# A change to a kernel

A Trainium2 kernel in Tile. Each change is traced through the code before it is run; then its result is given, and at the end why.

## The inputs

From the reference program:

~~~python
D_MODEL = 1024
BATCH = 1
SEQ = 1024
DEPTH = 2
D_INNER = 2 * D_MODEL
D_MLSTM = D_INNER // 2
D_RET = D_INNER - D_MLSTM
N_HEADS_MLSTM = 4
N_HEADS_RET = 4
HD_M = D_MLSTM // N_HEADS_MLSTM
HD_R = D_RET // N_HEADS_RET
CONV_K = 4
CHUNK = 64
EPS = 1e-6
ROPE_BASE = 10000.0
D_IN_PROJ = 5 * D_MLSTM + 2 * N_HEADS_MLSTM + 4 * D_RET
kernel_name = 'hybrid_mlstm_retention_parallel_heads'
_drawn_inputs = setup_inputs
def setup_inputs(seed: int = 0) -> dict:
    key = jax.random.key(seed)
    ks = jax.random.split(key, 16)
    f32 = jnp.float32
    x = jax.random.normal(ks[0], (BATCH, SEQ, D_MODEL), f32)
    c = jax.random.normal(ks[1], (BATCH, D_MODEL), f32)
    offset = jax.random.randint(ks[2], (BATCH, 1), 0, 4096, dtype=jnp.int32)
    positions = offset + jnp.arange(SEQ, dtype=jnp.int32)[None, :]
    w_ada = jax.random.normal(ks[3], (DEPTH, D_MODEL, 3 * D_MODEL), f32) * (0.5 * D_MODEL ** -0.5)
    b_ada = jax.random.normal(ks[4], (DEPTH, 3 * D_MODEL), f32) * 0.02
    norm_g = 1.0 + 0.02 * jax.random.normal(ks[5], (DEPTH, D_MODEL), f32)
    w_in = jax.random.normal(ks[6], (DEPTH, D_MODEL, D_IN_PROJ), f32) * (D_MODEL ** -0.5)
    conv_w = jax.random.normal(ks[7], (DEPTH, CONV_K, 2 * D_MLSTM), f32) * (CONV_K ** -0.5)
    conv_b = jax.random.normal(ks[8], (DEPTH, 2 * D_MLSTM), f32) * 0.02
    b_igate = jax.random.normal(ks[9], (DEPTH, N_HEADS_MLSTM), f32) * 0.1
    b_fgate = (jnp.linspace(3.0, 6.0, N_HEADS_MLSTM, dtype=f32)[None, :]
               + 0.1 * jax.random.normal(ks[10], (DEPTH, N_HEADS_MLSTM), f32))
    gn_m = 1.0 + 0.02 * jax.random.normal(ks[11], (DEPTH, D_MLSTM), f32)
    gn_r = 1.0 + 0.02 * jax.random.normal(ks[12], (DEPTH, D_RET), f32)
    w_out = jax.random.normal(ks[13], (DEPTH, D_INNER, D_MODEL), f32) * (D_INNER ** -0.5)
    final_g = 1.0 + 0.02 * jax.random.normal(ks[14], (D_MODEL,), f32)
    return {'x': x, 'c': c, 'positions': positions, 'w_ada': w_ada, 'b_ada': b_ada,
            'norm_g': norm_g, 'w_in': w_in, 'conv_w': conv_w, 'conv_b': conv_b,
            'b_igate': b_igate, 'b_fgate': b_fgate, 'gn_m': gn_m, 'gn_r': gn_r,
            'w_out': w_out, 'final_g': final_g}
def setup_inputs(seed=0):
    import zlib
    import numpy as np
    out = dict(_drawn_inputs(seed))
    spreads = {}
    factors = {'norm_g': 6.316,
     'conv_b': 64.0,
     'b_igate': 200.0,
     'gn_m': 22.254,
     'gn_r': 8.0,
     'final_g': 24.489}
    for name, (base, spread) in spreads.items():
        noise = np.random.default_rng([zlib.crc32(name.encode()), seed]).standard_normal(out[name].shape)
        drawn = base * np.exp(spread * noise) if base else spread * noise
        out[name] = __import__('jax').numpy.asarray(drawn.astype(out[name].dtype))
    for name, factor in factors.items():
        out[name] = (out[name] * factor).astype(out[name].dtype)
    return out
~~~

## The kernel

This version passes the check below. Parts that the changes do not touch are left out, as marked.

~~~python
import math
from contextlib import ExitStack
import numpy as np
import concourse.bass as bass
import concourse.tile as tile
from concourse import mybir
from concourse.masks import make_identity
from concourse._compat import with_exitstack
F32 = mybir.dt.float32
F32R = mybir.dt.float32r
I32 = mybir.dt.int32
AF = mybir.ActivationFunctionType
ALU = mybir.AluOpType
PSUM = bass.MemoryType.PSUM
DRAM = bass.MemoryType.DRAM
P = 128
D = 1024
T = 1024
DEPTH = 2
HD = 256
NH = 4
KT = D // P
HALF = 512
CH = 256
NCH = T // CH
EPS = 1e-6
OFF_MQ, OFF_MK, OFF_MV, OFF_MO, OFF_MZ, OFF_I = 0, 1024, 2048, 3072, 4096, 5120
OFF_RQ, OFF_RK, OFF_RV, OFF_RZ = 5128, 6152, 7176, 8200
MAG_Q = 1.5 * 2.0 ** 17
MAG_I = 1.5 * 2.0 ** 23
BIG = 1e30
GAMMA = [1.0 - 2.0 ** (-5.0 - h) for h in range(NH)]
C_FREQ = 0
C_GS = 1
C_EPS = 9
N_CONST = 17
def shape_constants():
    c = np.zeros((P, N_CONST), np.float32)
    step = np.arange(128, dtype=np.float32) * (np.float32(1.0) / np.float32(127.0))
    c[:, C_FREQ] = np.float32(1.0) / (10000.0 ** step.astype(np.float64)).astype(np.float32)
    p = np.arange(P, dtype=np.float64)
    for h in range(NH):
        for tt in range(2):
            c[:, C_GS + 2 * h + tt] = GAMMA[h] ** (-(p + 128 * tt))
            c[:, C_EPS + 2 * h + tt] = EPS * 256.0 * GAMMA[h] ** (-2.0 * (p + 128 * tt))
    return c
def two_pi_split():
    c = 1.0 / (2.0 * math.pi)
    def top(v):
        m, e = math.frexp(v)
        return math.ldexp(round(m * 4096.0) / 4096.0, e)
    c1 = top(c)
    c2 = top(c - c1)
    return c1, c2, float(np.float32(c - c1 - c2))
@with_exitstack
def tile_hybrid_trunk(ctx, tc, x, c, positions, w_ada, b_ada, norm_g, w_in, conv_w, conv_b,
                      b_igate, b_fgate, gn_m, gn_r, w_out, final_g, consts, out):
    nc = tc.nc
    V, A, G, PE, Q = nc.vector, nc.scalar, nc.gpsimd, nc.tensor, nc.sync
    x = x[0]
    out = out[0]
    cst = ctx.enter_context(tc.tile_pool(name="cst", bufs=1))
    big = ctx.enter_context(tc.tile_pool(name="big", bufs=59))
    wrk = ctx.enter_context(tc.tile_pool(name="wrk", bufs=2))
    dpool = ctx.enter_context(tc.tile_pool(name="dram", bufs=1, space=DRAM))
    pp = ctx.enter_context(tc.tile_pool(name="pp", bufs=4, space=PSUM))
    pa = ctx.enter_context(tc.tile_pool(name="pa", bufs=4, space=PSUM))
    uid = [0]
    def nm(s):
        uid[0] += 1
        return f"{s}_{uid[0]}"
    def bt(dt=F32, n=512):
        return big.tile([P, n], dt, tag="b", name=nm("b"))
    def wt(tag, n, bufs, dt=F32):
        return wrk.tile([P, n], dt, tag=tag, bufs=bufs, name=nm(tag))
    def ps_a():
        return pa.tile([P, 512], F32, tag="a", name=nm("pa"))
    def ps_p():
        return pp.tile([P, 512], F32, tag="p", name=nm("pp"))
    def f(ap):
        return ap.bitcast(F32)
    clock = [0]
    pending = []
    def launch(gen, delay=0):
        uid[0] += 1
        pending.append([clock[0] + delay, uid[0], gen])
    def tick():
        clock[0] += 1
        while True:
            due = [p for p in pending if p[0] <= clock[0]]
            if not due:
                return
            p = min(due, key=lambda q: (q[0], q[1]))
            try:
                p[0] = clock[0] + next(p[2])
            except StopIteration:
                pending.remove(p)
    def drain():
        while pending:
            tick()
    def run_units(gen):
        for _ in gen:
            tick()
    def mm3(o, lt, rt, start, stop):
        PE.matmul(o, lt[0], rt[0], start=start, stop=False)
        PE.matmul(o, lt[0], rt[1], start=False, stop=False)
        PE.matmul(o, lt[1], rt[0], start=False, stop=stop)
    ident = cst.tile([P, P], F32, tag="ident", name="ident")
    make_identity(nc, ident)
    ones = cst.tile([P, P], F32, tag="ones", name="ones")
    V.memset(ones, 1.0)
    mhalf = cst.tile([P, 4], F32, tag="mhalf", name="mhalf")
    V.memset(mhalf, -0.5)
    rmask = cst.tile([P, 384], F32, tag="rmask", name="rmask")
# ... lines 115 to 117 left out
    kc = cst.tile([P, N_CONST], F32, tag="kc", name="kc")
    Q.dma_start(kc, consts)
    xdr = [dpool.tile([P, D], F32, name=f"xdr{i}") for i in range(8)]
    ndr = [[[dpool.tile([8, 32, HALF], F32, name=f"ndr{l}_{h}_{i}") for i in range(2)] for h in range(8)]
           for l in range(DEPTH)]
    gdr = [[[[dpool.tile([P, HALF], F32, name=f"gdr{l}_{h}_{m}_{i}") for i in range(2)] for m in range(2)]
            for h in range(8)] for l in range(DEPTH)]
    kdr = [[[dpool.tile([HD, HALF], F32, name=f"kdr{l}_{h}_{i}") for i in range(2)] for h in range(8)]
           for l in range(DEPTH)]
    mdr = [dpool.tile([NH, T], F32, name=f"mdr{l}") for l in range(DEPTH)]
    cols = [None, None]
    gsh = [cst.tile([P, 2, KT], F32, tag=f"gsh{l}", name=f"gsh{l}") for l in range(DEPTH)]
    def load_cols_raw(l, q):
        rows = wt("rows", P, 2)
        q.dma_start(rows[0:8, :], norm_g[l].rearrange("(r c) -> r c", c=P))
        q.dma_start(rows[8:24, :], conv_b[l].rearrange("(r c) -> r c", c=P))
        q.dma_start(rows[24:88, :], conv_w[l].rearrange("t (r c) -> (t r) c", c=P))
        q.dma_start(rows[88:96, :], gn_m[l].rearrange("(r c) -> r c", c=P))
        q.dma_start(rows[96:104, :], gn_r[l].rearrange("(r c) -> r c", c=P))
        q.dma_start(rows[104:128, :], b_ada[l].rearrange("(r c) -> r c", c=P))
        bg = cst.tile([P, 1], F32, tag=f"bg{l}", name=f"bg{l}")
        q.dma_start(bg[0:4, :], b_fgate[l].unsqueeze(1))
        q.dma_start(bg[32:36, :], b_igate[l].unsqueeze(1))
        return rows, bg
    def load_cols(l, rb):
        rows, bg = rb
        pt = ps_a()
        PE.transpose(pt[:, 0:P], rows, ident)
        cl = cst.tile([P, P], F32, tag=f"cols{l}", name=f"cols{l}")
        V.tensor_copy(cl, pt[:, 0:P])
        V.tensor_scalar(cl[:, 88:96], cl[:, 88:96], 0.25, None, ALU.mult)
        V.tensor_scalar(cl[:, 96:104], cl[:, 96:104], 0.5, None, ALU.mult)
        cols[l] = (cl, bg)
    def gn_col(l, h, ct):
        return cols[l][0][:, 88 + 2 * h + ct:89 + 2 * h + ct]
    cact = cst.tile([P, KT], F32, tag="cact", name="cact")
    cth = cst.tile([P, KT], F32, tag="cth", name="cth")
    def load_cact(crow):
        pt = ps_a()
        PE.transpose(pt[:, 0:8], crow[0:8, :], ident[0:8, 0:8])
        A.activation(cth, pt[:, 0:8], AF.Tanh, scale=0.5)
        V.scalar_tensor_tensor(cact, cth, 1.0, pt[:, 0:8], ALU.add, ALU.mult)
        V.tensor_scalar(cact, cact, 0.5, None, ALU.mult)
    def finish_gsh(l, k, n, psh, psc):
        cl = cols[l][0]
        V.tensor_tensor(gsh[l][:, 1, k:k + n], psh, cl[:, 104 + k:104 + k + n], ALU.add)
        t1 = wt("sm1", 4, 2)[:, 0:n]
        V.scalar_tensor_tensor(t1, psc, 1.0, cl[:, 112 + k:112 + k + n], ALU.add, ALU.add)
        V.tensor_tensor(gsh[l][:, 0, k:k + n], t1, cl[:, k:k + n], ALU.mult)
    def ada_load(l, g):
        raws = []
        for part in range(4):
            for which in range(2):
                raw = bt().rearrange("p (a b) -> p a b", a=2)
                Q.dma_start(raw, w_ada[l, part * 256:(part + 1) * 256, which * D + g * 256:which * D + (g + 1) * 256]
                            .rearrange("(a p) b -> p a b", p=P))
                raws.append(raw)
        return raws
    def ada_products(raws, g, pad):
        for part in range(4):
            for which in range(2):
                for a in range(2):
                    for i in range(2):
                        o = g * 32 + (which * 2 + i) * 8 + part * 2 + a
                        PE.matmul(pad[:, o:o + 1], raws[part * 2 + which][:, a, i * P:(i + 1) * P],
                                  cact[:, part * 2 + a:part * 2 + a + 1], start=True, stop=True)
    def ada_finish(g, pad):
        t4 = wt("sm4", 4, 2)
        V.tensor_reduce(t4, pad[:, g * 32:(g + 1) * 32].rearrange("p (c k) -> p c k", k=8), mybir.AxisListType.X,
                        ALU.add)
        finish_gsh(0, 2 * g, 2, t4[:, 0:2], t4[:, 2:4])
# ... lines 189 to 203 left out
    def ada_columns_later(l):
        for half in range(2):
            accs = []
            for which in range(2):
                yield from ada_rows(l, which * D + half * 512, accs)
            pt = ps_a()
            for which in range(2):
                for i in range(4):
                    PE.matmul(pt[:, which * 4 + i:which * 4 + i + 1], accs[which][:, i * P:(i + 1) * P], ones[:, 0:1],
                              start=True, stop=True)
            finish_gsh(l, half * 4, 4, pt[:, 0:4], pt[:, 4:8])
            yield 1
    def gate_rows(l, res):
        for half in range(2):
# ... lines 218 to 228 left out
    def norm_scale(xt, sst, act_rows=()):
        for tt in range(4):
            for cc in range(2):
                if tt in act_rows:
                    A.activation(xt[tt][cc], xt[tt][cc], AF.Copy, scale=sst[tt])
                else:
                    V.tensor_scalar(xt[tt][cc], xt[tt][cc], sst[tt], None, ALU.mult)
    def norm_transpose(xt, k):
        pt = ps_a()
        for tt in range(4):
            PE.transpose(pt[:, tt * P:(tt + 1) * P], xt[tt][k // 4][:, (k % 4) * P:(k % 4 + 1) * P], ident)
        return pt
    def norm_split(l, pt, hT, half, k, on_act=False):
        hf = wt("acc", 512, 4)
        if on_act:
            A.activation(hf, pt, AF.Identity, scale=gsh[l][:, 0, k:k + 1], bias=gsh[l][:, 1, k:k + 1])
        else:
            V.tensor_scalar(hf, pt, gsh[l][:, 0, k:k + 1], gsh[l][:, 1, k:k + 1], ALU.mult, ALU.add)
        hH, hL = bt(F32R), bt(F32R)
        A.copy(hH, hf)
        G.tensor_tensor(hL, hf, f(hH), ALU.subtract)
        hT[k][half] = (hH, hL)
    def load_w_raw(src, c0, n):
        kk = 512 // n
        raws = []
        for p in range(KT // kk):
            raw = wt("raw", 512, 3)
            Q.dma_start(raw.rearrange("p (a b) -> p a b", a=kk),
                        src[p * kk * P:(p + 1) * kk * P, c0:c0 + n].rearrange("(a p) b -> p a b", p=P))
            raws.append(raw)
            yield raw
    def split_w(raw, n):
        wH, wL = wt("wH", 512, 5, F32R), wt("wL", 512, 5, F32R)
        split_to((wH, wL), raw)
        return [(wH[:, a * n:(a + 1) * n], wL[:, a * n:(a + 1) * n]) for a in range(512 // n)]
    def load_w(src, c0, n):
        res = []
        for raw in load_w_raw(src, c0, n):
            res += split_w(raw, n)
        return res
    def half_block(pt, w, hT, half, k0, k1):
        for k in range(k0, k1):
            mm3(pt, w[k], hT[k][half], k == 0, k == KT - 1)
    def proj_units(w, hT, evac):
        for half in range(2):
            pt = ps_p()
            for k0 in (0, 4):
                half_block(pt, w, hT, half, k0, k0 + 4)
                if k0:
                    evac(half, pt)
                yield
    rdr = [[dpool.tile([P, HALF], F32, name=f"rdr{i}{j}") for i in range(2)] for j in range(2)]
# ... lines 281 to 349 left out
        for half in range(2):
# ... lines 351 to 355 left out
    def gate_chain(l, pgs, gt):
        bg = cols[l][1]
        COL = wt("COL", 8 * 16, 1)
# ... lines 359 to 361 left out
        for half in range(2):
# ... lines 363 to 371 left out
        for half in range(2):
# ... lines 373 to 376 left out
        for half in range(2):
# ... lines 378 to 388 left out
            V.tensor_tensor(lir[0:4], lir[0:4], liq[0:4], ALU.subtract)
            T4, uh, mx = bt(), bt(), bt()
            G.memset(T4, 0.0)
            V.tensor_tensor(uh[0:4], liq[0:4], bq[0:4], ALU.subtract)
            V.tensor_copy(T4[0:4], uh[0:4])
            V.tensor_tensor(T4[32:36], lir[0:4], br[0:4], ALU.subtract)
            V.tensor_tensor_scan(mx[0:4], on4[0:4], uh[0:4], prev.get("mx", 0.0), ALU.mult, ALU.max)
            Q.dma_start(mdr[l][:, half * HALF:(half + 1) * HALF], mx[0:4])
            V.tensor_copy(T4[64:68], mx[0:4])
            V.tensor_tensor(uh[0:4], bq[0:4], mx[0:4], ALU.add)
            V.tensor_tensor(T4[96:100], uh[0:4], br[0:4], ALU.add)
            prev = {"bq": bq[0:4, 511:512], "br": br[0:4, 511:512], "mx": mx[0:4, 511:512]}
            T4s.append(T4)
        yield 12
        for half in range(2):
            T4 = T4s[half]
            pt = ps_a()
            for i in range(4):
                PE.transpose(pt[:, i * P:(i + 1) * P], T4[:, i * P:(i + 1) * P], ident)
            V.tensor_copy(C4[:, half * 4:(half + 1) * 4],
                          pt.rearrange("p (t k h) -> p t k h", t=4, k=4)[:, :, :, 0:4])
        ME = wt("ME", 16, 1)
# ... lines 411 to 436 left out
    def z_evac(res, m, store=None):
        def evac(half, pz):
            th = wt("th", 512, 5)
            A.activation(th, pz, AF.Tanh, scale=0.5)
            g = wt("g", 512, 4)
            V.scalar_tensor_tensor(g, th, 1.0, pz, ALU.add, ALU.mult)
            res[m][half] = g
            if store is not None:
                Q.dma_start(store[m][half], g)
        return evac
    def o_evac(res, m, store):
        def evac(half, po):
            th = wt("th", 512, 5)
            A.activation(th, po, AF.Tanh, scale=0.5)
            V.scalar_tensor_tensor(res[m][half], th, 1.0, res[m][half], ALU.add, ALU.mult)
            Q.dma_start(store[m][half], res[m][half])
        return evac
    def zcol(hg, m):
        return (OFF_MZ if hg < 4 else OFF_RZ) + (hg % 4) * HD + m * P
    def ocol(hg, m):
        return OFF_MO + hg * HD + m * P
    def gate_path(l, hg, hT, res, m0=0, m1=2):
        for m in range(m0, m1):
            w = load_w(w_in[l], zcol(hg, m), P)
            yield from proj_units(w, hT, z_evac(res, m, None if hg < 4 else gdr[l][hg]))
            if hg < 4:
                w = load_w(w_in[l], ocol(hg, m), P)
                yield from proj_units(w, hT, o_evac(res, m, gdr[l][hg]))
# ... lines 465 to 467 left out
        for half in range(2):
# ... lines 469 to 498 left out
    def v0_splits(gt, vraw, vs):
        for j in range(NCH):
            vs.append(v_split(0, gt, vraw[j], j))
            yield 1
    def split_to(dst, src, eng=G):
        A.copy(dst[0], src)
        eng.tensor_tensor(dst[1], src, f(dst[0]), ALU.subtract)
    def q_split(src, res, half):
        for jj in range(2):
            q2 = bt(F32R)
            split_to((q2[:, 0:CH], q2[:, CH:2 * CH]), src[:, jj * CH:(jj + 1) * CH])
            res[half * 2 + jj] = q2
# ... lines 511 to 514 left out
        A.activation(acc, pt, AF.Identity, bias=cl[:, 8 + ct:9 + ct], scale=cl[:, 72 + ct:73 + ct])
# ... lines 516 to 523 left out
        A.activation(th, acc, AF.Tanh, scale=0.5)
        V.scalar_tensor_tensor(acc, th, 1.0, acc, ALU.add, ALU.mult)
        return acc
    def k_store(src, l, hg, m, half):
        zt = wt("th", 512, 5)
        n = HALF - half * CH
        a = n // P
        V.transpose(zt[:, 0:n].rearrange("p (b a c) -> p a b c", a=a, c=32),
                    src[:, 0:n].rearrange("p (a b c) -> p a b c", a=a, c=32))
        Q.dma_start(kdr[l][hg][half][m * P:(m + 1) * P, 0:n], zt[:, 0:n])
    def k_rows(l, hg, j, kt, gt):
        h, ml = hg % 4, hg < 4
        half = j // 2
# ... lines 537 to 562 left out
            def evac(half, pt):
                acc = conv_silu(l, hg, which, m, half, pt, halo)
                if not which:
                    q_split(acc, res[m], half)
                    return
                t2 = (bt(F32R), bt(F32R))
                split_to(t2, acc)
                res[m][half] = t2
                k_store(acc, l, hg, m, half)
                if m:
                    for j in ((0, 1), (2,))[half]:
                        launch(k_rows(l, hg, j, kt, gt), 1)
# ... lines 575 to 578 left out
        def evac0(half, p0):
            s, u = wt("acc", 512, 4), wt("acc", 512, 4)
            V.tensor_tensor(s, p0, cosT[half], ALU.mult)
            V.tensor_tensor(u, p0, sinT[half], ALU.mult)
            su.append((s, u))
# ... lines 584 to 605 left out
    def load_rotary(rot):
        for which in range(2):
            for i in range(2):
                t = wt("dm", 512, 2) if which == 0 else wt("nd", 516, 1) if i == 0 else wt("kw", 512, 1)
                Q.dma_start(t[:, 0:HALF], rdr[which][i])
                rot[which].append(t[:, 0:HALF])
    def attention(l, hg, gt, qT, kT, kt, vs, gp, rot):
        h, ml = hg % 4, hg < 4
        W = HD + 2 if ml else HD
# ... lines 615 to 709 left out
                q = wt("qd", 2, 2)
                V.scalar_tensor_tensor(q, den, -1.0, den, ALU.mult, ALU.max)
                V.tensor_tensor(q, q, gt["em3"][:, h, 2 * j:2 * j + 2], ALU.max)
                V.reciprocal(q, q)
                V.tensor_tensor(va, mv3[:, :, 1], q, ALU.mult)
                V.tensor_tensor(va, va, q, ALU.mult)
                V.tensor_scalar(va, va, EPS, None, ALU.add)
                G.tensor_tensor(rs, va, mhalf[:, 0:2], ALU.pow)
                V.tensor_tensor(rs, rs, q, ALU.mult)
            else:
                V.tensor_tensor(va, mv3[:, :, 1], kc[:, C_EPS + 2 * h:C_EPS + 2 * h + 2], ALU.add)
                G.tensor_tensor(rs, va, mhalf[:, 0:2], ALU.pow)
            nmu = wt("nmu", 2, 2)
            V.scalar_tensor_tensor(nmu, mv3[:, :, 0], -1.0, rs, ALU.mult, ALU.mult)
            n3 = wt("n", 512, 1).rearrange("p (a b) -> p a b", a=2)
            for tt in range(2):
                A.activation(n3[:, tt, :], src[tt], AF.Identity, scale=rs[:, tt:tt + 1], bias=nmu[:, tt:tt + 1])
            nrm[j] = n3
        def finish(j):
            half = j // 2
            if j % 2 == 0:
                st["z"] = wt("zt", 1024, 1)
            z5 = st["z"].rearrange("p (b t c) -> p t b c", b=8, c=32)[:, 2 * (j % 2):2 * (j % 2) + 2]
            V.transpose(z5, nrm[j].rearrange("p a (b c) -> p a b c", c=32))
            if j % 2 == 0:
                return
            for tb in range(4):
                last = Q.dma_start(ndr[l][hg][half][:, :, tb * P:(tb + 1) * P].rearrange("b j t -> j b t"),
                                   st["z"][tb * 32:(tb + 1) * 32, :].rearrange("p (b t) -> p b t", b=8))
            if hg == 3 and j == NCH - 1:
                with tc.issue_after(last.ins):
                    load_rotary(rot)
        scores(0)
        yield 1
        scores(1)
        yield 1
        for j in range(NCH):
            values(j)
            yield 1
            if j < NCH - 1:
                update(j)
            yield 1
            if j + 2 < NCH:
                scores(j + 2)
            if hg != 3:
                yield 1
            finish(j)
            yield 1
    class OutLoads:
        def __init__(self, l):
            self.l, self.yT, self.ready = l, [None] * 16, []
            self.todo = [(half, cc, k) for half in range(2) for cc in range(2) for k in range(16)]
        def stage(self, n=1):
            for half, cc, k in self.todo[:n]:
                raw = wt("raw", 512, 3)
                Q.dma_start(raw, w_out[self.l, k * P:(k + 1) * P, cc * 512:(cc + 1) * 512])
                wH, wL = wt("wH", 512, 5, F32R), wt("wL", 512, 5, F32R)
                split_to((wH, wL), raw, G)
                if cc == 0:
                    hg, ct = k // 2, k % 2
                    yr, gr = wt("g", 512, 4), wt("g", 512, 4)
                    Q.dma_start(yr, ndr[self.l][hg][half].rearrange("b j t -> (b j) t")[ct * P:(ct + 1) * P])
                    Q.dma_start(gr, gdr[self.l][hg][ct][half])
                    g4 = gr.rearrange("p (a b c) -> p a b c", a=4, c=32)
                    V.tensor_tensor(g4, yr.rearrange("p (b a c) -> p a b c", a=4, c=32), g4, ALU.mult)
                    y2 = (bt(F32R), bt(F32R))
                    gn = gn_col(self.l, hg, ct)
                    A.activation(y2[0], gr, AF.Copy, scale=gn)
                    V.scalar_tensor_tensor(y2[1], gr, gn, f(y2[0]), ALU.mult, ALU.subtract)
                    self.yT[k] = y2
                self.ready.append((self.yT[k], (wH, wL)))
            del self.todo[:n]
        def take(self):
            self.stage()
            return self.ready.pop(0)
    def out_units(l, half, cc, loads, gb, xnew, ss, done=None):
        banks = [ps_a() if cc else ps_p() for _ in range(4)]
        def product(k, piece, tt):
            (yH, yL), w = piece
            ts = slice(tt * P, (tt + 1) * P)
            mm3(banks[tt], (yH[:, ts], yL[:, ts]), w, k == 0, k == 15)
        together = 12 if done else 16
        for k in range(together):
            piece = loads.take()
            for tt in range(4):
                product(k, piece, tt)
            yield
        if not done:
            out_evac(l, half, cc, banks, gb, xnew, ss, range(4))
        else:
            pieces = [loads.take() for _ in range(together, 16)]
            for tt in range(4):
                for k in range(together, 16):
                    product(k, pieces[k - together], tt)
                out_evac(l, half, cc, banks, gb, xnew, ss, (tt,))
                done((tt,))
                yield
    def out_evac(l, half, cc, banks, gb, xnew, ss, rows):
        for tt in rows:
            row = half * 4 + tt
            xr = bt()
            srcx = x[row * P:(row + 1) * P] if l == 0 else xdr[row]
            Q.dma_start(xr, srcx[:, cc * 512:(cc + 1) * 512])
            tmp = wt("th", 512, 5)
            V.tensor_tensor(tmp, banks[tt], gb[cc], ALU.mult)
            V.tensor_tensor(xr, xr, tmp, ALU.add)
            if l < DEPTH - 1:
                Q.dma_start(xdr[row][:, cc * 512:(cc + 1) * 512], xr)
            A.activation(tmp, xr, AF.Square, accum_out=ss[:, tt, cc:cc + 1])
            xnew[tt][cc] = xr
    def new_ss():
        return cst.tile([P, 8], F32, tag="ss", bufs=2, name=nm("ss")).rearrange("p (a b) -> p a b", a=4)
    def row_rstd(ss, tag, rows=(0, 1, 2, 3)):
        n = len(rows)
        s = cst.tile([P, 4], F32, tag=tag, bufs=2, name=nm("s"))[:, 0:n]
        V.tensor_tensor(s, ss[:, rows[0]:rows[-1] + 1, 0], ss[:, rows[0]:rows[-1] + 1, 1], ALU.add)
        rs = cst.tile([P, 4], F32, tag=tag + "r", bufs=2, name=nm("rs"))
        V.tensor_scalar(s, s, 1.0 / D, EPS, ALU.mult, ALU.add)
        G.tensor_tensor(rs[:, 0:n], s, mhalf[:, 0:n], ALU.pow)
        return [rs[:, tt:tt + 1] for tt in range(n)]
    def norm_later(l, xt, ss, hT, half):
        sst = row_rstd(ss, "nrm")
        norm_scale(xt, sst)
        yield 4
        for k in range(KT):
            norm_split(l, norm_transpose(xt, k), hT, half, k)
            yield 1
    def final_rows(xn, ss, half, fg, rows):
        sst = row_rstd(ss, "nrm", rows)
        for tt in rows:
            V.tensor_tensor(xn[tt][1], xn[tt][1], fg[1], ALU.mult)
        for tt, rs in zip(rows, sst):
            row = half * 4 + tt
            for cc in range(2):
                if cc:
                    V.tensor_scalar(xn[tt][cc], xn[tt][cc], rs, None, ALU.mult)
                else:
                    A.activation(xn[tt][cc], xn[tt][cc], AF.Copy, scale=rs)
                Q.dma_start(out[row * P:(row + 1) * P, cc * 512:(cc + 1) * 512], xn[tt][cc])
    manual = ctx.enter_context(tc.manual_schedule(engines={mybir.EngineType.PE}))
    startup = tc.manual_schedule()
    startup.__enter__()
    hT = [[None, None] for _ in range(KT)]
    def load_x(half):
        xt = [[bt() for _ in range(2)] for _ in range(4)]
        for tt in range(4):
            row = half * 4 + tt
            for cc in range(2):
                Q.dma_start(xt[tt][cc], x[row * P:(row + 1) * P, cc * 512:(cc + 1) * 512])
        return xt
    def squares(xt, ss, tts):
        for tt in tts:
            for cc in range(2):
                o = wt("th", 512, 5)
                if tt % 2:
                    V.scalar_tensor_tensor(o, xt[tt][cc], 1.0, xt[tt][cc], ALU.mult, ALU.mult,
                                           accum_out=ss[:, tt, cc:cc + 1])
                else:
                    A.activation(o, xt[tt][cc], AF.Square, accum_out=ss[:, tt, cc:cc + 1])
    def w_raw(col, p):
        raw = bt()
        Q.dma_start(raw.rearrange("p (a b) -> p a b", a=4),
                    w_in[0, p * 512:(p + 1) * 512, col:col + P].rearrange("(a p) b -> p a b", p=P))
        return raw
    xss = [new_ss(), new_ss()]
    crow = wt("rows", P, 2)
    Q.dma_start(crow[0:8, :], c[0].rearrange("(r c) -> r c", c=P))
    xts = [load_x(0)]
    crb = load_cols_raw(0, A)
    araw = [ada_load(0, 0)]
    rz, ro = [w_raw(zcol(0, 0), 0)], [w_raw(ocol(0, 0), 0)]
    araw.append(ada_load(0, 1))
    xts.append(load_x(1))
    araw.append(ada_load(0, 2))
    rz.append(w_raw(zcol(0, 0), 1))
    ro.append(w_raw(ocol(0, 0), 1))
    araw.append(ada_load(0, 3))
    rz1 = [w_raw(zcol(0, 1), p) for p in range(2)]
    load_cact(crow)
    squares(xts[0], xss[0], range(4))
    load_cols(0, crb)
    norm_scale(xts[0], row_rstd(xss[0], "nrm"), (0, 2))
    pad = ps_a()
    ada_products(araw[0], 0, pad)
    ada_finish(0, pad)
    wz, wo = split_w(rz[0], P), split_w(ro[0], P)
    for l in range(DEPTH):
        gt = {}
        gp = [[None, None], [None, None]]
        if l > 0:
            wz, wo = load_w(w_in[l], zcol(0, 0), P), load_w(w_in[l], ocol(0, 0), P)
        pgs = []
        pzo = [[None, None], [None, None]]
        def first(half, k):
            if k == 0:
                pzo[0][half], pzo[1][half] = ps_p(), ps_p()
            half_block(pzo[0][half], wz, hT, half, k, k + 1)
            half_block(pzo[1][half], wo, hT, half, k, k + 1)
        if l == 0:
            seq = [(half, k) for g in range(2) for half in range(2) for k in range(4 * g, 4 * g + 4)]
            for i in range(len(seq) + 2):
                if i < len(seq):
                    half, k = seq[i]
                    pt = norm_transpose(xts[half], k)
                if i >= 2:
                    first(*seq[i - 2])
                if i in (2, 6, 10):
                    g = (i + 2) // 4
                    ada_products(araw[g], g, pad)
                    ada_finish(g, pad)
                if i < len(seq):
                    norm_split(0, pt, hT, half, k)
                if i == 2:
                    squares(xts[1], xss[1], range(4))
                    norm_scale(xts[1], row_rstd(xss[1], "nrm"), (0, 2))
                if i == 6:
                    wz += split_w(rz[1], P)
                    wo += split_w(ro[1], P)
            wz1 = split_w(rz1[0], P)
            startup.__exit__(None, None, None)
            wz1 += split_w(rz1[1], P)
            load_cols(1, load_cols_raw(1, Q))
        else:
            for half in range(2):
                for k in range(KT):
                    first(half, k)
                    tick()
                if half == 0:
                    drain()
        for half in range(2):
            z_evac(gp, 0)(half, pzo[0][half])
            o_evac(gp, 0, gdr[l][0])(half, pzo[1][half])
        if l > 0:
            wz1 = load_w(w_in[l], zcol(0, 1), P)
        run_units(proj_units(wz1, hT, z_evac(gp, 1)))
        vraw = []
        run_units(v0_units(l, load_v0(l), hT, vraw, pgs))
        launch(gate_chain(l, pgs, gt))
        run_units(proj_units(load_w(w_in[l], ocol(0, 1), P), hT, o_evac(gp, 1, gdr[l][0])))
        gb = []
        for hg in range(8):
            ml = hg < 4
            if hg == 0:
                rot = [[], []]
            if hg > 0:
                gp = [[None, None], [None, None]]
                run_units(gate_path(l, hg, hT, gp, 0, 1 if hg == 7 else 2))
            vs = []
            kt = [None] * NCH
            kT = [[None, None], [None, None]]
            qT = [[None] * NCH, [None] * NCH]
            if hg == 4:
                run_units(v_path(l, hg, hT, gt, vs))
            for which, res in ((0, qT), (1, kT)):
                if hg == 0 and which:
                    launch(v0_splits(gt, vraw, vs), 2)
                if ml:
                    run_units(qk_ml(l, hg, which, hT, gt, kt, res))
                else:
                    run_units(qk_ret(l, hg % 4, which, hT, kt, res, *rot))
            if hg not in (0, 4):
                run_units(v_path(l, hg, hT, gt, vs))
            launch(attention(l, hg, gt, qT, kT, kt, vs, gp, rot), 2 if hg == 0 else 0)
            if hg == 7:
                loads = OutLoads(l)
                loads.stage(1)
                run_units(gate_path(l, hg, hT, gp, 1))
                loads.stage(1)
            if hg == 0 and l == 0:
                launch(rotary_tables(), 22)
            if hg == 5:
                launch(gate_rows(l, gb))
            if hg == 2 and l + 1 < DEPTH:
                launch(ada_columns_later(l + 1))
        nhT = [[None, None] for _ in range(KT)]
        if l == DEPTH - 1:
            fg = []
            for cc in range(2):
                t = bt()
                Q.dma_start(t, final_g[cc * 512:(cc + 1) * 512].unsqueeze(0).to_broadcast([P, 512]))
                fg.append(t)
        for half in range(2):
            xn = [[None, None] for _ in range(4)]
            ss = new_ss()
            run_units(out_units(l, half, 0, loads, gb, xn, ss))
            if l < DEPTH - 1:
                run_units(out_units(l, half, 1, loads, gb, xn, ss))
                launch(norm_later(l + 1, xn, ss, nhT, half))
            else:
                for tt in range(4):
                    V.tensor_tensor(xn[tt][0], xn[tt][0], fg[0], ALU.mult)
                if half == 0:
                    run_units(out_units(l, half, 1, loads, gb, xn, ss))
                    final_rows(xn, ss, half, fg, range(4))
                else:
                    run_units(out_units(l, half, 1, loads, gb, xn, ss, lambda rows: final_rows(xn, ss, 1, fg, rows)))
        hT = nhT
_INS = ['x', 'c', 'positions', 'w_ada', 'b_ada', 'norm_g', 'w_in', 'conv_w', 'conv_b', 'b_igate', 'b_fgate',
        'gn_m', 'gn_r', 'w_out', 'final_g']
_OUTS = [((1, T, D), 'float32')]
def kernel(**inputs):
    import numpy as _np
    import concourse.bacc as _bacc
    from concourse.bass_utils import run_bass_kernel_spmd as _run
    nc = _bacc.Bacc("TRN2", target_bir_lowering=False, num_devices=1)
    arrays, args = {}, []
    for name in _INS:
        a = _np.ascontiguousarray(inputs[name])
        arrays[f"in_{name}_dram"] = a
        args.append(nc.dram_tensor(f"in_{name}_dram", a.shape, mybir.dt.from_np(a.dtype), kind="ExternalInput").ap())
    a = shape_constants()
    arrays["in_consts_dram"] = a
    args.append(nc.dram_tensor("in_consts_dram", a.shape, mybir.dt.from_np(a.dtype), kind="ExternalInput").ap())
    for i, (shape, dtype) in enumerate(_OUTS):
        dt = mybir.dt.from_np(_np.dtype(dtype))
        args.append(nc.dram_tensor(f"out_{i}_dram", shape, dt, kind="ExternalOutput").ap())
    with tile.TileContext(nc) as tc:
        tile_hybrid_trunk(tc, *args)
    r = _run(nc, [arrays], core_ids=[0])
    got = tuple(r.results[0][f"out_{i}_dram"] for i in range(len(_OUTS)))
    return got[0]
~~~

## The check

Each version is built for the chip and then run in the instruction-level simulator with its race detector on. The run must end, and the outputs must be finite and agree with the reference within bounds. A version can fail by a data race, a semaphore race, a deadlock, NaN or inf, wrong values, a read of memory that it has not written, or a refusal by the build. The simulator fills memory that was never written with NaN and refuses most reads of bytes that still belong to an earlier tile. Tile gives a tile its slot at its first write; tiles of one tag take their slots in the order in which the code first writes them, while other ready work may be reordered; a deadlock over slots is found when the kernel is built.

## Change 1, to the kernel above

~~~diff
--- before.py
+++ after.py
@@ -907,22 +907,22 @@
             half_block(pzo[1][half], wo, hT, half, k, k + 1)
         if l == 0:
             seq = [(half, k) for g in range(2) for half in range(2) for k in range(4 * g, 4 * g + 4)]
-            for i in range(len(seq) + 2):
-                if i < len(seq):
-                    half, k = seq[i]
-                    pt = norm_transpose(xts[half], k)
-                if i >= 2:
-                    first(*seq[i - 2])
-                if i in (2, 6, 10):
-                    g = (i + 2) // 4
-                    ada_products(araw[g], g, pad)
-                    ada_finish(g, pad)
-                if i < len(seq):
-                    norm_split(0, pt, hT, half, k)
-                if i == 2:
+            script = "T0 T1 T2 F0 A1 T3 F1 N F2 F3 A2 T4 T5 W T6 F4 T7 F5 T8 F6 A3 T9 F7"
+            script += "".join(f" T{i} F{i - 2}" for i in range(10, 16)) + " F14 F15"
+            for step in script.split():
+                n = int(step[1:] or 0)
+                if step[0] == "T":
+                    half, k = seq[n]
+                    norm_split(0, norm_transpose(xts[half], k), hT, half, k)
+                elif step[0] == "F":
+                    first(*seq[n])
+                elif step[0] == "A":
+                    ada_products(araw[n], n, pad)
+                    ada_finish(n, pad)
+                elif step[0] == "N":
                     squares(xts[1], xss[1], range(4))
                     norm_scale(xts[1], row_rstd(xss[1], "nrm"), (0, 2))
-                if i == 6:
+                else:
                     wz += split_w(rz[1], P)
                     wo += split_w(ro[1], P)
             wz1 = split_w(rz1[0], P)
~~~

### Trace

1. The diff has one hunk, in the `l == 0` branch.
 - The index loop over `len(seq) + 2` becomes a script of steps T, F, A, N and W.
 - T joins `norm_transpose` (tag "a" PSUM, reading `xts`) with `norm_split` (reading `gsh[0]`, writing "acc" and two "b" tiles).
 - F calls `first` (tag "p" PSUM, `wz`, `wo`, `hT`).
 - A calls `ada_products` and `ada_finish` (`araw`, `pad`, `gsh[0]`).
 - N scales `xts[1]`, and W extends `wz` and `wo` (tags "wH" and "wL").
 - Shapes, pools and bufs are unchanged. Only the order moves.

2. Script parsing. `seq` runs g, then half, then k. Indices 0..3 are (0,0)..(0,3), 4..7 are (1,0)..(1,3), 8..11 are (0,4)..(0,7), and 12..15 are (1,4)..(1,7). The fixed part has T0..T9 and F0..F7. The generated part gives T10 F8 through T15 F13, then F14 F15. Each T and each F occurs once. A1, A2 and A3 occur once, as do N and W. `int(step[1:] or 0)` handles the bare "N" and "W". W reaches the final `else`, and no other letter does.

3. Does each F follow the T that makes its operand? F0 follows T0, F1 follows T3, and F2 and F3 come after that. F4 follows T6, F5 follows T7, F6 follows T8, and F7 follows T9. In the tail F8 follows T10 and F13 follows T15. Every `hT[k][half]` is assigned before `half_block` reads it. That closes.

4. Is `wz[k]` long enough? `split_w(rz[0], P)` gives four entries, k 0..3. The first F with k = 4 is F8, and W stands between T5 and T6. With W the live "wH" tiles are 4 of 5, and `wz1 = split_w(rz1[0], P)` makes the fifth tile of the tag. The next `split_w(rz1[1], P)` follows the last F, so an old slot can be released. No cycle is visible.

5. Is `xts[1]` scaled before it is transposed? Index 4 is the first with half 1. N precedes T4 in the script. The transposes of T0..T3 read `xts[0]`, scaled before the loop. This is sound.

6. PSUM. `pad` holds one of four "a" banks for A0..A3, and each T's bank is freed by its own `norm_split`, which now directly follows. The "p" tiles are two at F0 and two at F4, four in all. Each `pzo` bank keeps one accumulation group: start at k 0, stop at k 7, in the order F0..F3 then F8..F11 for half 0. `ada_products` writes single columns with start and stop in `pad`, which carries no other open group. On PSUM, the Trainium skill says a start clears bits over the bank, not data, so earlier columns already summed are unharmed.

7. "b" slots. Before the loop, 16 tiles for x, 32 for ada and 6 for `rz`, `ro` and `rz1` make 54. `araw[0]` (8), `rz[0]` and `ro[0]` have their last readers before the loop, leaving 44. T0, T1 and T2 take 6, reaching 50 of 59, before A1 frees 8 more. T3 takes 2, and A2 then frees 8. Slots do not run out.

8. Now the `gsh` columns, the second operand of a T step. `norm_split` reads `gsh[l][:, 0, k:k + 1]` and `gsh[l][:, 1, k:k + 1]`. The writer is `finish_gsh(0, 2 * g, 2, ...)` from `ada_finish(g, pad)`: g = 0 writes columns 0 and 1, g = 1 columns 2 and 3, g = 2 columns 4 and 5, g = 3 columns 6 and 7. Which columns exist at each T?
 - T0 (k 0) and T1 (k 1): A0 ran before the loop, with `ada_finish(0, pad)`. Good.
 - T2: `seq[2]` is (0, 2), so k is 2. The script reads "T0 T1 T2 F0 A1". Only A0 has run, so column 2 is not yet written.
 - T3 (k 3) follows A1. Good.
 - T4..T7 (k 0..3) follow A1. Good.
 - T8, T9 (k 4, 5) follow A2. Good.
 - T10 (k 6) and T11 (k 7) follow A3. Good. T12..T15 also follow it.

9. Did the old loop have the same order at i = 2? There it ran the transpose for index 2, then `first(*seq[0])`, then `ada_products` and `ada_finish` with g = 1, and only after these `norm_split(0, pt, hT, half, k)`. The split was held back until columns 2 and 3 existed. Joining the transpose and the split in one T step removes that placement for T2 alone. The other two A steps were put before the T steps that need them.

10. Could anything else have written column 2? `gsh` is one "cst" tile per layer with its own tag, and the printed lines show no memset of it. `gsh0` is a name private to this function. Its other printed writer is `ada_columns_later(l + 1)`, which writes `gsh[1]`, much later. The omitted lines 115 to 117 stand before `gsh` is created. Left-out `ada_rows` runs only inside the later generator.

11. Could the scheduler move A1's write ahead of the read? Tile records dependencies from the order of the code. The read in T2 comes first and A1's write second, which is a write after a read, so the write must wait for the read. Both are on VectorE too, inside `startup = tc.manual_schedule()`. No schedule lets T2 see A1's values.

12. Consequence. `V.tensor_scalar(hf, pt, gsh[l][:, 0, 2:3], gsh[l][:, 1, 2:3], ...)` takes two [P, 1] scalars from bytes never written. The tile already has its slot from A0's write to columns 0 and 1, so the build has a placed tile and need not object. The simulator holds NaN in those bytes. All of `hf` for (half 0, k 2) becomes NaN, goes into `hT[2][0]`, and F2 multiplies it into both `pzo` banks of half 0. Every later projection of half 0 would carry it too.

13. Weighing. Steps 2 to 7 close: parsing, operands, weight lists, PSUM banks and slots hold. The fault of steps 8 to 11 is certain on every schedule: T2 reads scale and shift columns 2 of `gsh0` before A1 produces them. The first event is the read of unwritten SBUF. NaN in the results is its consequence, and the nearest rival label. The expected result is a failure by a read of memory never written.

Verdict before the run: it reads memory that it has not written, or goes out of bounds (chance of passing: 3 in 100).

### Result

The version read memory that it had not written, or went out of bounds.

~~~text
RuntimeError: Attempt to read data for sbuf tensor gsh0_225 (id: 11) accessed memory that's uninitialized
~~~

## Trying a fix

Step 8 of the trace found this fault: the uninitialized tensor in the message, `gsh0_225`, is `gsh[0]`, whose columns 2 and 3 come from A1. A repair can place T2 behind A1, which also keeps the joined transpose and split.

~~~diff
--- before.py
+++ after.py
@@ -908,5 +908,5 @@
         if l == 0:
             seq = [(half, k) for g in range(2) for half in range(2) for k in range(4 * g, 4 * g + 4)]
-            script = "T0 T1 T2 F0 A1 T3 F1 N F2 F3 A2 T4 T5 W T6 F4 T7 F5 T8 F6 A3 T9 F7"
+            script = "T0 T1 F0 A1 T2 T3 F1 N F2 F3 A2 T4 T5 W T6 F4 T7 F5 T8 F6 A3 T9 F7"
             script += "".join(f" T{i} F{i - 2}" for i in range(10, 16)) + " F14 F15"
             for step in script.split():
~~~

Every T now reads columns already written: A0 covers T0 and T1, A1 covers T2 to T7, A2 covers T8 and T9, A3 the rest. F2 still follows T2. The "b" tiles reach 48 before A1 releases eight, below the earlier 50. F0 needs only T0 and the first weight pieces. The remaining risk is a second fault hidden behind the early stop, but weights, banks and slots all count out. Chance of passing: 93 in 100.

The patched version passed the check.

The run confirms that T2 behind A1 clears the check; the patched version was not run on a chip. The patch cures the fault and keeps the joined step. It gives up only the T2 transpose ahead of F0 and A1; A1 moved before T2 would also do. In the forecast, "A1 covers T2 to T7" and "A3 the rest" are false: T4 and T5 read A0's columns, T12 and T13 read A2's.

## Why change 1 failed

The rule comes from the code and the message: a column of `gsh` must be written, earlier in the code, before the split that reads it. Before the change, the late `norm_split` in each pass of the loop kept that order, although the transpose for the same index had already been issued. A chip would be harmed (not run): the k = 2 block of the first half would be scaled and shifted by whatever bytes lay in SBUF.

The trace in hindsight. Step 8 decided it, by laying each T against the columns that the A steps had written; step 9 confirmed it from the old loop. The "b" count agrees for the failing version: 54 tiles, 44 after the early readers, 50 at T2. In the patched version the count before A1 is 48. The first result settles that the build accepts the partly written tile and that the simulator stops at the read, so the NaN spread described in step 12 was not run. Step 10 set aside left-out lines 115 to 117 by their position before `gsh` is created. Its claim that `ada_rows` runs only inside the later generator cannot be checked, because most of the body of `gate_rows` is left out; the verdict does not need it, since `gate_rows` is launched only after this loop.

To carry over. When a reordering joins two calls that were issued apart, list what ran between them; whatever there writes an operand of the second call must stay ahead of the joined call. Here, set each `norm_split` index k against the columns that earlier `ada_finish` calls filled.
